# A change to a kernel

A Trainium2 kernel in raw Bass. Each change is traced through the code before it is run; then its result is given, and at the end why.

## The inputs

From the reference program:

~~~python
D_MODEL = 1024
BATCH = 1
SEQ = 512
DEPTH = 1
PLE_DIM = 256
MIX_WIDTH = D_MODEL
ATTN_WIDTH = MIX_WIDTH // 2
SGU_WIDTH = MIX_WIDTH - ATTN_WIDTH
HEAD_DIM = 64
N_ATTN_HEADS = ATTN_WIDTH // HEAD_DIM
N_SGU_GROUPS = 4
SGU_GROUP_DIM = SGU_WIDTH // N_SGU_GROUPS
SGU_CHUNK = 128
DILATION_PAIRS = ((128, 1), (512, 4), (2048, 16))
QBLK = 128
D_FF = ((8 * D_MODEL + 3 * 256 - 1) // (3 * 256)) * 256
PROJ_COLS = 3 * ATTN_WIDTH + 2 * SGU_WIDTH
EPS = 1e-6
NEG = -1e30
DEPTH_2 = 2
N_MIXERS = 2
N_A_LAYERS = (DEPTH_2 + 1) // 2
N_B_LAYERS = DEPTH_2 // 2
Q_BLOCK = 128
SB_HEADS = 16
SB_HEAD_DIM = D_MODEL // SB_HEADS
DSA_HEADS = 16
DSA_LATENT = 128
DSA_V_DIM = D_MODEL // DSA_HEADS
IDX_HEADS = 8
IDX_DIM = 64
TOPK_MAX = 256
DSA_IN = DSA_HEADS * DSA_LATENT + DSA_LATENT + IDX_HEADS * IDX_DIM + IDX_DIM + IDX_HEADS
NUM_BUCKETS = 32
MAX_DISTANCE = 128
FFN_DIM = 2816
CONV_W = 3
RMS_EPS = 1e-6
NEG_2 = -1e30
_drawn_inputs = setup_inputs
def setup_inputs(seed=0):
    out = dict(first_inputs(seed))
    for name, value in second_inputs(seed + 1).items():
        if name != "x":
            out[name + "_2"] = value
    return out
def setup_inputs(seed=0):
    import zlib
    import numpy as np
    out = dict(_drawn_inputs(seed))
    spreads = {}
    factors = {'sgu_ln_g': 3.478,
     'sgu_ln_b': 6.822,
     'b_pe_gate': 8.0,
     'ada_b_2': 6.372,
     'norm_mix_2': 6.356,
     'norm_ffn_2': 4.896,
     'dsa_q_norm_2': 8.0,
     'dsa_k_norm_2': 8.0,
     'rel_bias_2': 5.067,
     'ffn_conv_b_2': 8.0}
    for name, (base, spread) in spreads.items():
        noise = np.random.default_rng([zlib.crc32(name.encode()), seed]).standard_normal(out[name].shape)
        drawn = base * np.exp(spread * noise) if base else spread * noise
        out[name] = __import__('jax').numpy.asarray(drawn.astype(out[name].dtype))
    for name, factor in factors.items():
        out[name] = (out[name] * factor).astype(out[name].dtype)
    return out
~~~

## The kernel

This version passes the check below. Parts that the changes do not touch are left out, as marked.

~~~python
from contextlib import ExitStack
import math
import numpy as np
import concourse.bass as bass
from concourse import mybir
F32 = mybir.dt.float32
F32R = mybir.dt.float32r
BF16 = mybir.dt.bfloat16
U32 = mybir.dt.uint32
ACT = mybir.ActivationFunctionType
ALU = mybir.AluOpType
P = 128
S = 512
D = 1024
DC = D // P
TT = S // P
# ... lines 17 to 23 left out
D_HEADS, D_LAT, D_V = 16, 128, 64
# ... lines 25 to 31 left out
RAW = 4
SPLIT = 4
X_PARTS = 4
MOD = 6 * DC
# ... lines 36 to 44 left out
START, _n = {}, 0
for _name, _count in PHASES:
    START[_name] = _n
    _n += _count
N_BLOCKS = _n
# ... lines 50 to 76 left out
NORM_GROUPS = {"pre_mix": (8,), "sgu": (4,), "attn": (4,), "post_mix": (7, 1), "pre_ffn": (8,),
               "post_ffn": (6, 1, 1), "mix0": (7, 1), "ffn0": (7, 1), "mix1": (7, 1), "ffn1": (7, 1)}
NORM_CHUNKS = {name: sum(groups) for name, groups in NORM_GROUPS.items()}
HALVED = ("mix0", "ffn0", "mix1", "ffn1")
HALF = S // 2
HALF_PIECES = 4 + 2 * 4
# ... lines 83 to 89 stand in the diff
    NORM_INDEX[_name], SQUARE_AT[_name], GROUP_AT[_name], ADDED_AT[_name] = _n, _k, _g, _added
    if _name in HALVED:
        _pieces, _adds = (DOWN_PIECES, DOWN_PIECES - 2) if _name == "mix1" else (HALF_PIECES, HALF_PIECES - 1)
# ... lines 93 to 96 left out
    before = 0
# ... lines 98 to 101 left out
X_AT = {"post_mix": 0, "post_ffn": 5, "pe_gate": 13, "out2": 25, "down2": 37, "out3": 53, "down3": 65}
# ... lines 103 to 114 left out
def two_blocks(nc, x_in, p_in, vecs_in, stream_in, ada_in, consts_in, bias_in, onehot_in, rel_in,
               sgu_g_in, sgu_b_in, bs_in, ws_in, c_in, scratch, out):
    ctx = ExitStack()
    def sb(name, shape, dt=F32, stack=None):
        return (stack or ctx).enter_context(nc.sbuf_tensor(name, shape, dt))
    def sem(name):
        return ctx.enter_context(nc.semaphore(name))
    with ctx:
        x = sb("x", [P, DC, S])
        a_hi = sb("a_hi", [P, DC, S], F32R)
        a_lo = sb("a_lo", [P, DC, S], F32R)
# ... lines 126 to 131 stand in the diff
            y = sb("y", [P, DC, S], F32, first)
            bias = sb("bias", [P, DC, S], F32, first)
        with ExitStack() as second:
            soft = sb("soft", [P, 2 * DC, S], F32, second)
            ctx.push(second.pop_all())
        squares = sb("squares", [P, 2, S])
# ... lines 138 to 143 left out
        ident_b = sb("ident_b", [P, P], BF16)
        strict_b = sb("strict_b", [P, P], BF16)
        mods = sb("mods", [P, 2 * MOD])
# ... lines 147 to 159 stand in the diff
            sgu_g = sb("sgu_g", [P, P], F32, first)
# ... lines 161 to 166 stand in the diff
        with ExitStack() as first:
            cond = sb("cond", [P, D], F32, first)
        with ExitStack() as second:
            k_lat = sb("k_lat", [P, S], F32, second)
# ... lines 171 to 176 stand in the diff
        last_banks = two_banks[3]
        rstd_bank = bank[5]
        cond_bank = last_banks[:].rearrange("p n s -> p (n s)")
# ... lines 180 to 190 left out
        def f32(ap):
            return ap.bitcast(F32)
        raw_landed = [sem(f"raw_landed{j}") for j in range(RAW)]
# ... lines 194 to 196 left out
        block_done = sem("block_done")
# ... lines 198 to 208 left out
        sq_ready, sq_added, group_used = sem("sq_ready"), sem("sq_added"), sem("group_used")
        rms_ready, inverse_step, rstd_ready = sem("rms_ready"), sem("inverse_step"), sem("rstd_ready")
        scaled_ready, hi_ready, lo_ready, lo_pool_ready = sem("scaled_ready"), sem("hi_ready"), sem("lo_ready"), sem("lo_pool_ready")
        x_ready, x_pool_ready = sem("x_ready"), sem("x_pool_ready")
# ... lines 213 to 225 left out
        wi_rows, wi_ready, wi_taken = sem("wi_rows"), sem("wi_ready"), sem("wi_taken")
        tokens_done = sem("tokens_done")
        relu_ready, index_ready, index_added = sem("relu_ready"), sem("index_ready"), sem("index_added")
# ... lines 229 to 235 stand in the diff
            if name == "pe_gate" and n <= 0:
                return banks_free["act"], 4 + before["act"] + n
            if eng == "x":
                return x_ready, X_AT[name] + n
# ... lines 240 to 258 left out
        def pe_three_passes(pe, o, lhs_hi, lhs_lo, rhs_hi, rhs_lo, start, stop, **kw):
            pe.matmul(o, lhs_hi, rhs_hi, start=start, stop=False, **kw)
            pe.matmul(o, lhs_hi, rhs_lo, start=False, stop=False, **kw)
            return pe.matmul(o, lhs_lo, rhs_hi, start=False, stop=stop, **kw)
        HOLDS = 90
        def pe_tile(pe, name, j, i, first_bank=0, norm=None):
# ... lines 265 to 275 left out
            m.then_inc(block_done, 1)
        def pe_tile_pair(pe, name, j, chunks, high, low, start=True, stop=True, after=None):
# ... lines 278 to 281 left out
            for k in chunks:
                cols = slice(k * P, (k + 1) * P)
                pe.wait_ge(*high(k))
# ... lines 285 to 288 left out
                for o, s in tiles:
                    last = stop and k == chunks[-1]
                    m = pe.matmul(o[:], w_hi[:, s, cols], a_lo[:, k, :], start=False, stop=last, skip_group_check=True)
                    if last:
                        m.then_inc(block_done, 1)
                if after is not None:
                    after(k)
        def pe_first_gates(pe, name, norm):
            tiles = [(bank[j], (START[name] + j) % SPLIT) for j in range(4)]
            def products(those, chunks):
                for k in chunks:
                    cols = slice(k * P, (k + 1) * P)
                    pe.wait_ge(hi_ready, SPLIT_AT[norm] + k + 1)
                    for o, s in those:
                        pe.matmul(o[:], w_hi[:, s, cols], a_hi[:, k, :], start=k == 0, stop=False, skip_group_check=True)
                        pe.matmul(o[:], w_lo[:, s, cols], a_hi[:, k, :], start=False, stop=False, skip_group_check=True)
                    pe.wait_ge(*low_done(norm, k))
                    for o, s in those:
                        m = pe.matmul(o[:], w_hi[:, s, cols], a_lo[:, k, :], start=False, stop=k == DC - 1, skip_group_check=True)
                        if k == DC - 1:
                            m.then_inc(block_done, 1)
# ... lines 310 to 325 left out
        def pe_sum_half(pe, name, h):
            pe.wait_ge(sq_added, ADDED_AT[name] + (7, DOWN_PIECES - 2 if name == "mix1" else HALF_PIECES - 1)[h])
            if h:
                pe.wait_ge(scaled_ready, T_AT[name] + DC)
            for t in (2 * h, 2 * h + 1):
                m = pe.matmul(sum_columns(name)[:, t:t + 1], square_sum[:, GROUP_AT[name] % 2, t * P:(t + 1) * P], ones[:, 0:1],
                              start=t == 2 * h, stop=True, skip_group_check=True)
            m.then_inc(group_used, 1)
# ... lines 334 to 338 left out
        def pe_late_halves(pe, name, norm, summed=4):
            for h in range(2):
                for c in range(4, DC):
# ... lines 342 to 344 left out
                    if c % 2 == 0:
                        pe.wait_ge(x_ready, X_AT[name] + 2 * h + (c - 4) // 2 + 1)
                    for k in range(DC):
                        m = pe_three_passes(pe, late_tile(c, h), w_hi[:, s, k * P:(k + 1) * P], w_lo[:, s, k * P:(k + 1) * P],
                                            a_hi[:, k, tokens_of(h)], a_lo[:, k, tokens_of(h)], k == 0, k == DC - 1, skip_group_check=True)
                    m.then_inc(block_done if h else half_done, 1)
                    if h and c == summed:
# ... lines 352 to 358 stand in the diff
                sets = [(j, bank[j][:, tokens_of(h)], (START[name] + j) % SPLIT) for j in tiles]
                for k in chunks:
                    cols = slice(k * P, (k + 1) * P)
                    pe.wait_ge(hi_ready, SPLIT_AT[norm] + DC * h + k + 1)
                    for _, o, s in sets:
                        pe.matmul(o, w_hi[:, s, cols], a_hi[:, k, tokens_of(h)], start=k == 0, stop=False, skip_group_check=True)
                        pe.matmul(o, w_lo[:, s, cols], a_hi[:, k, tokens_of(h)], start=False, stop=False, skip_group_check=True)
                    pe.wait_ge(lo_ready, LOW_AT[norm] + DC * h + k + 1)
                    for _, o, s in sets:
                        m = pe.matmul(o, w_hi[:, s, cols], a_lo[:, k, tokens_of(h)], start=False, stop=k == DC - 1, skip_group_check=True)
                        if h and k == DC - 1:
# ... lines 370 to 381 stand in the diff
        def pe_tiles(pe, name, split=None, norm=None, done=0, end=None):
            n = COUNT[name] if end is None else end
# ... lines 384 to 386 left out
            if split == "attn":
# ... lines 388 to 417 left out
        def pe_first_values(pe):
            pe_begin(pe, "bv")
            pe.wait_ge(x_ready, X_AT["pe_gate"] + 8)
            for h in range(2):
                tokens = (2 * h, 2 * h + 1)
                if h:
                    pe.wait_ge(x_ready, X_AT["pe_gate"] + HALF_PIECES)
                for k in range(DC):
# ... lines 426 to 436 left out
                    for t in tokens:
                        m = pe.matmul(bank[t][:], a_lo[:, k, t * P:(t + 1) * P], hi, start=False, stop=k == DC - 1)
                        if t == TT - 1 and k2:
                            m.then_inc(block_done, 1)
# ... lines 441 to 446 left out
        def pe_token_tiles(pe, name, halves=1, split=None, between=None, first_half=0):
            if name != "v" and not first_half:
                pe_begin(pe, name)
            for h in range(first_half, halves):
                for b in range(4):
# ... lines 452 to 455 left out
                    for t, k2 in ([(t, k2) for k2 in range(2) for t in range(TT)] if first else
# ... lines 457 to 466 left out
                        if split and h == t == 0:
                            pe.wait_ge(*low_done(split, k))
                        m = pe_three_passes(pe, bank[t][:], xh, xl, hi, lo, k == 0, k == DC - 1)
                        if t == TT - 1 and k2:
                            m.then_inc(block_done, 1)
# ... lines 472 to 482 left out
        def pe_sum_group(pe, name, g):
            size, before = NORM_GROUPS[name][g], sum(NORM_GROUPS[name][:g])
            if size > 1:
                pe.wait_ge(sq_added, ADDED_AT[name] + before + size - g - 1)
# ... lines 487 to 499 left out
        def pe_norm(pe, name, first=0):
# ... lines 501 to 503 left out
        def pe_down_halves(pe, name, last, norm):
            for h in range(2):
                for n, c in enumerate(DOWN_ORDER):
                    if h:
                        pe.wait_ge(x_ready, X_AT[name] + n + 1)
                    for i in last:
                        s, j = (START[name] + i) % SPLIT, i % 4
                        m = pe_three_passes(pe, bank[c][:, tokens_of(h)], w_hi[:, s, c * P:(c + 1) * P], w_lo[:, s, c * P:(c + 1) * P],
                                            a_hi[:, j, tokens_of(h)], a_lo[:, j, tokens_of(h)], False, i == FC - 1, skip_group_check=True)
                        if h and n == DC - 1:
                            m.then_inc(block_done, 1)
                    if not h:
                        m.then_inc(half_done, 1)
                    elif n < DC - 1:
                        m.then_inc(down_done, 1)
# ... lines 519 to 525 stand in the diff
                hi, lo = (first_hi, first_lo) if start else (a_hi[:, j, :], a_lo[:, j, :])
                s = (START[name] + j) % SPLIT
                pe.wait_ge(split_ready, START[name] + 1 + i)
                pe.wait_ge(lo_ready, LOW_AT[name] + 1 + i)
                for c in (4, 5, 6, 7, 0, 1, 2, 3) if start else range(DC):
                    if start and c == 0:
                        pe_begin(pe, {"down1": "pe_proj", "down2": "qi", "down3": "end"}[name])
                    m = pe_three_passes(pe, bank[c][:], w_hi[:, s, c * P:(c + 1) * P], w_lo[:, s, c * P:(c + 1) * P],
                                        hi, lo, start, False, skip_group_check=True)
                    if c == (3 if start else DC - 1):
                        m.then_inc(block_done, 1)
# ... lines 537 to 548 left out
            for c in range(DC):
                for i in last:
# ... lines 551 to 553 left out
                    if c == DC - 1:
                        m.then_inc(block_done, 1)
# ... lines 556 to 701 left out
        def dve_pairs(v):
# ... lines 703 to 715 left out
            for t in range(2, TT):
                v.wait_ge(block_done, START["v"] + 4)
                v.tensor_scalar(big[:, 8 + t, :], bank[t][:], first_rstd[:, t:t + 1], None, ALU.mult).then_inc(banks_free["dve"], 1)
            for step in range(A_FIRST, n + A_TURN):
# ... lines 720 to 723 left out
                if step - 1 in A_GATING:
                    c = A_GATING.index(step - 1)
                    v.wait_ge(hi_ready, SPLIT_AT["sgu"] + c + 1)
                    v.tensor_tensor(a_lo[:, 4 + c, :], gating(c), f32(a_hi[:, 4 + c, :]), ALU.subtract).then_inc(lo_ready, 1)
# ... lines 728 to 738 left out
        def act_copy(a, u):
# ... lines 740 to 743 left out
            a.activation(y[:, u % 4, 0:cols], a_turned(u)[:, 0:cols], ACT.Copy).then_inc(a_sems["copied"], 1)
# ... lines 745 to 749 left out
        def act_pairs(a):
            n = len(a_units)
            def evacuate(c):
                a.wait_ge(a_sems["out"], 8 * c + 8)
                a.activation(big[:, c, :], bank[6 + c % 2][:], ACT.Copy).then_inc(a_sems["evac"], 1)
            for step in range(A_FIRST, n + A_TURN):
                if step < n:
                    act_exp(a, step)
                if step in A_GATING:
                    c = A_GATING.index(step)
                    a.wait_ge(scaled_ready, T_AT["sgu"] + c + 1)
                    a.activation(a_hi[:, 4 + c, :], gating(c), ACT.Copy).then_inc(hi_ready, 1)
# ... lines 762 to 767 left out
        D_STEPS = [(c, i) for c in range(D_HEADS // 2) for i in range(TT)]
        D_TURN, D_OUT = 2, 4
        D_NORM, D_COPY, D_EVACUATE = 1, 3, 5
        d_scores, d_masked, d_exp, d_rden, d_normed, d_turned, d_copied, d_out = (
            sem(f"d_{k}") for k in ("scores", "masked", "exp", "rden", "normed", "turned", "copied", "out"))
        def d_place(q):
            i = D_STEPS[q][1]
# ... lines 775 to 801 stand in the diff
                    pe.wait_ge(d_copied, q + 1)
                    if c >= 2 and i == 0:
                        pe.wait_ge(*low_done("dattn", c - 2))
# ... lines 805 to 818 left out
        def dve_attention(v):
            n = len(D_STEPS)
            for step in range(n + D_EVACUATE):
                if step < n:
                    c, i = D_STEPS[step]
                    cols = P * (i + 1)
                    for side in range(2):
                        h = 2 * c + side
                        v.wait_ge(d_scores, d_ready(step, side))
# ... lines 828 to 835 left out
                if 0 <= q < n:
# ... lines 837 to 841 left out
                    scores = d_place(q)
                    v.tensor_tensor(d_weights(tmp, q), scores, d_statistic(rden, q, n=2).unsqueeze(2).broadcast_to(list(scores.shape)),
                                    ALU.mult).then_inc(d_normed, 1)
# ... lines 845 to 850 stand in the diff
                q = step - D_COPY
                if 0 <= q < n:
# ... lines 853 to 855 left out
                    a.activation(d_weights(probs_t, q), d_place(q), ACT.Copy).then_inc(d_copied, 1)
                if step < n:
                    for side in range(2):
                        b = d_place(step)[:, side, :]
# ... lines 860 to 865 stand in the diff
                    a.wait_ge(d_out, q + 1)
                    a.activation(a_hi[:, c, :], out_bank(2 * c)[:], ACT.Copy).then_inc(hi_ready, 1)
# ... lines 868 to 885 left out
        def pe_dense(pe, name, i, b):
# ... lines 887 to 892 left out
            m.then_inc(block_done, 1)
        def pe_stick(pe):
            def logits(c, side, j, first):
                o, at = b_bank(side, j)
# ... lines 897 to 900 left out
            def mask(side, j):
                o, at = b_bank(side, j)
# ... lines 903 to 926 left out
            def turn(c):
                pe.wait_ge(b_weights, B_UNITS * (c + 1))
                for u in range(B_UNITS):
                    for side in range(2):
                        for j in range(TT):
                            if b_place(side, j)[0] != u:
                                continue
                            o, at = b_bank(side, j)
# ... lines 935 to 938 left out
            def outputs(c):
                copied(c + 1)
                pe.wait_ge(*freed("bqk", 2 * min(c + 2, B_PAIRS)))
                for j in range(TT):
                    for side in range(2):
                        u, at = b_place(side, j)
# ... lines 945 to 982 left out
        def dve_stick(v):
            def left(c, u):
                v.wait_ge(b_keep, B_UNITS * c + u + 1)
                for side in range(2):
                    for j in range(TT):
                        if b_place(side, j)[0] == u:
                            o, at = b_bank(side, j)
# ... lines 990 to 1084 left out
        def act_square(a, name, c, src):
            g, place, added = square_place(name, c)
            g += GROUP_AT[name]
            if place == 0:
                if g >= 2:
                    a.wait_ge(group_used, g - 1)
                dst = square_sum[:, g % 2, :]
            else:
                if added >= 2:
                    a.wait_ge(sq_added, added - 1)
                dst = square_buf(name, added)
            a.activation(dst, src, ACT.Square).then_inc(sq_ready, 1)
# ... lines 1097 to 1105 left out
        half_sum = bank[7]
        def scaled_half(c):
            return bank[(4, 6)[c % 2]][:, 0:HALF]
        def act_halves(a, update, name, shift):
            def square(p):
                c, cols = piece(p)
                added = ADDED_AT[name] + p - 1
                a.wait_ge(x_ready, X_AT[update] + p + 1)
                if p == 0:
                    dst = half_sum[:, cols]
                else:
                    a.wait_ge(sq_added, added - 1)
                    dst = squares[:, added % 2, cols]
                a.activation(dst, x[:, c, cols], ACT.Square).then_inc(sq_ready, 1)
            def high(h, c):
                a.wait_ge(scaled_ready, T_AT[name] + DC * h + c + 1)
                a.activation(a_hi[:, c, tokens_of(h)], scaled_half(c), ACT.Identity, bias=shift(c)).then_inc(hi_ready, 1)
            return square, high
        def act_halved_norm(a, update, name, shift):
            square, high = act_halves(a, update, name, shift)
# ... lines 1126 to 1137 left out
            for c in range(DC):
                high(1, c)
        def down_piece(p):
            return DOWN_ORDER[p % DC], tokens_of(p // DC)
        def down_added(name, p):
            return ADDED_AT[name] + p - 1 - (p > DC)
        def act_down_norm(a, update, name, shift):
# ... lines 1145 to 1169 stand in the diff
        def act_gate_norm(a):
            square, high = act_halves(a, "pe_gate", "mix0", lambda c: mod(0, 0, c))
            def gate(p):
                c, h = piece(p)[0], p // 4 - 1
                if h < 0:
                    a.wait_ge(block_done, START["pe_gate"] + p + 1)
                elif h == 0:
                    a.wait_ge(half_done, HALF_AT["pe_gate"] + p // 2 * 2 - 2)
                else:
                    a.wait_ge(block_done, START["pe_gate"] + p // 2 * 2 - 2)
# ... lines 1180 to 1215 left out
        def dve_inverse(v, steps, values, sums, width, rms_done, n):
            mean, a, b = (steps[:, k, :] for k in (1, 3, 4))
            result, r = values[:, 1, :], values[:, 2, :]
            v.tensor_scalar(mean, sums, 1.0 / width, EPS, ALU.mult, ALU.add).then_inc(inverse_step, 1)
# ... lines 1220 to 1226 left out
            v.scalar_tensor_tensor(result, b, 1.5, r, ALU.add, ALU.mult).then_inc(inverse_step, 1)
            v.wait_ge(inverse_step, 5 * n + 5)
        def dve_diag(v, name, add=True, wait=True):
# ... lines 1230 to 1236 left out
        def add_square(e, name, c):
            g, place, added = square_place(name, c)
            if place:
# ... lines 1240 to 1242 left out
                group = square_sum[:, (GROUP_AT[name] + g) % 2, :]
# ... lines 1244 to 1256 left out
        def write_low(e, sem_done, split, c, shift=None, first=0):
# ... lines 1258 to 1263 left out
        def dve_scale_split(v, name, split, chunks, srcs, gain, shift=None, first=0):
# ... lines 1265 to 1321 left out
        def _(sp):
# ... lines 1323 to 1329 left out
            def load(j, b):
                sp.wait_ge(split_ready, b - (RAW - 1))
# ... lines 1332 to 1337 left out
            for c in range(DC):
                sp.wait_ge(x_ready, X_AT["down3"] + c + 1)
# ... lines 1340 to 1342 left out
        def _(pool):
            def split(j, s, b, turn, wait=True):
                pool.wait_ge(raw_landed[j], turn * 16 + 16)
                if wait:
                    pool.wait_ge(block_done, b - (SPLIT - 1))
                pool.sem_inc(split_begun, 1)
                pool.tensor_scalar(w_hi[:, s, :], raw[:, j, :], 1.0, 1.0, ALU.mult, ALU.mult).then_inc(high_ready, 1)
                pool.wait_ge(high_ready, b + 1)
                pool.tensor_tensor(w_lo[:, s, :], raw[:, j, :], f32(w_hi[:, s, :]), ALU.subtract).then_inc(split_ready, 1)
            def split_stream(first, end):
                turns = (end - first) // RAW
                if turns:
                    with pool.Fori(0, turns) as r:
                        for j in range(first, first + RAW):
                            split(j % RAW, j % SPLIT, r * RAW + j, r + j // RAW)
                for b in range(first + turns * RAW, end):
                    split(b % RAW, b % SPLIT, b, b // RAW)
            pool.wait_ge(raw_landed[0], 16)
            pool.sem_inc(split_begun, 1)
            for n, (high, low) in enumerate(((half_high, half_ready), (high_ready, split_ready))):
                part = slice(n * S, (n + 1) * S)
                pool.tensor_scalar(w_hi[:, 0, part], raw[:, 0, part], 1.0, 1.0, ALU.mult, ALU.mult).then_inc(high, 1)
                pool.wait_ge(high, 1)
                pool.tensor_tensor(w_lo[:, 0, part], raw[:, 0, part], f32(w_hi[:, 0, part]), ALU.subtract).then_inc(low, 1)
            for b in range(1, SPLIT):
                split(b, b, b, 0, wait=False)
# ... lines 1369 to 1375 left out
            split_stream(START["gu1"] + SPLIT, START["out2"] + SPLIT)
            for k in POOL_LOWS["battn"]:
                halves_of_early(pool, k)
            split_stream(START["out2"] + SPLIT, START["qi"] + AHEAD)
            begun = START["qi"] + AHEAD
            for g in range(3):
# ... lines 1382 to 1387 stand in the diff
            split_stream(begun, START["out3"] + 1)
            pool.wait_ge(q_scaled_late, TT)
            pool.wait_ge(tables_landed, 32)
            pool.wait_ge(selected, TT)
            for n, (h, i) in enumerate(masked_units):
                cols = P * (i + 1)
# ... lines 1394 to 1403 stand in the diff
            for _ in range(HOLDS):
                pe.matmul(bank[5][:, 0:P], strict_b[:], strict_b[:], start=True, stop=True, skip_group_check=True)
            pe_token_tiles(pe, "z", split="pre_mix")
# ... lines 1407 to 1443 left out
            for b in range(2):
                s = (START["pe_proj"] + b) % SPLIT
                pe.wait_ge(split_ready, START["pe_proj"] + b + 1)
                for t in range(4):
# ... lines 1448 to 1452 left out
                    m.then_inc(*((pe_ready, 1) if t < 3 else (block_done, 1)))
# ... lines 1454 to 1456 left out
            pe_late_halves(pe, "pe_gate", "mix0", summed=5)
# ... lines 1458 to 1460 left out
            pe_tiles(pe, "out2", "battn", end=4)
            pe_late_halves(pe, "out2", "ffn0")
# ... lines 1463 to 1469 stand in the diff
                if first == 0:
                    pe.wait_ge(*freed("ki", 1))
# ... lines 1472 to 1480 left out
            def dq_block(g, b):
                i = 4 * g + b
                s = (START["dq"] + i) % SPLIT
                pe.wait_ge(split_ready, START["dq"] + i + 1)
                for t in range(TT):
                    if b == 0:
                        pe.wait_ge(*(freed("dq", 4 * (g - 1) + t + 1) if g else freed("lat", t // 3)))
# ... lines 1488 to 1493 left out
                    if t == TT - 1:
                        m.then_inc(block_done, 1)
                    if (i, t) in INDEX_PLACES:
                        index_scores(2 * INDEX_PLACES.index((i, t)))
            def turn_queries(g):
                if g == 0:
                    pe.wait_ge(relu_ready, 3 * IDX_HEADS)
                else:
                    pe.wait_ge(q_placed, 4 * g)
# ... lines 1503 to 1515 left out
            for i in range(D_HEADS):
# ... lines 1517 to 1523 left out
                if i == 1:
                    pe.wait_ge(inverse_step, 5 * INVERSE_LAT + 5)
                    pe_spread_rows(pe).then_inc(k_rstd_ready, 1)
# ... lines 1527 to 1545 left out
            pe_tiles(pe, "out3", "dattn", end=4)
# ... lines 1547 to 1550 left out
        def act_tile(a, name, n, b, dst, func=ACT.Copy, **kw):
            a.wait_ge(block_done, b + 1)
            a.activation(dst, bank[n % 4][:], func, **kw).then_inc(banks_free["act"], 1)
        def act_token_tile(a, name, h, t, dst, func=ACT.Copy, **kw):
# ... lines 1555 to 1729 left out
                act_tile(a, "qi", c, START["qi"] + c, big[:, 16 + c, :])
# ... lines 1731 to 1845 left out
        def dve_residual(v, update, layer, which, ready, norm=None):
# ... lines 1847 to 1868 left out
        def dve_half_steps(v, name, gain, shift):
# ... lines 1870 to 1879 left out
            def low(h, c):
                v.wait_ge(hi_ready, SPLIT_AT[name] + DC * h + c + 1)
                v.scalar_tensor_tensor(a_lo[:, c, tokens_of(h)], scaled_half(c), shift(c), f32(a_hi[:, c, tokens_of(h)]), ALU.add,
                                       ALU.subtract).then_inc(lo_ready, 1)
            return inverse, scale, low
        def dve_halved_norm(v, name, gain, shift, whole_tile, late_tiles):
            group = square_sum[:, GROUP_AT[name] % 2, :]
            def add_piece(p):
                added, cols = ADDED_AT[name] + p - 1, piece(p)[1]
                v.wait_ge(sq_ready, SQUARE_AT[name] + p + 1)
                v.wait_ge(sq_added, added)
                if p in (7, HALF_PIECES - 1):
                    v.wait_ge(group_used, GROUP_AT[name] - 1)
                    dst = group[:, cols]
                else:
                    dst = half_sum[:, cols]
                v.tensor_tensor(dst, half_sum[:, cols], squares[:, added % 2, cols], ALU.add).then_inc(sq_added, 1)
# ... lines 1897 to 1929 left out
        def dve_down_norm(v, update, name, layer, which, gain, shift):
            group = square_sum[:, GROUP_AT[name] % 2, :]
            def residual(p):
                c, cols = down_piece(p)
                if p < DC:
                    v.wait_ge(half_done, HALF_AT[update] + p + 1)
                else:
                    wait_down(v, 1, p - DC)
                v.scalar_tensor_tensor(x[:, c, cols], bank[c][:, cols], mod(layer, which, c), x[:, c, cols], ALU.mult,
                                       ALU.add).then_inc(x_ready, 1)
            def add(p):
# ... lines 1941 to 1947 stand in the diff
                if p > 1:
                    add(p - 1)
            residual(DC)
            add(DC - 1)
            residual(DC + 1)
            residual(DC + 2)
# ... lines 1954 to 1969 stand in the diff
            for c in range(DC):
                scale(1, c)
                if c:
# ... lines 1973 to 1975 left out
        def _(v):
            v.memset(strict_b[:], 0.0).then_inc(zeroed, 1)
            v.memset(big[BUCKETS:BUCKETS + 1, 21, SPAN - S:SPAN - S + D_HEADS], NEG).then_inc(masks_ready, 1)
            for c in range(DC):
                v.wait_ge(hi_ready, SPLIT_AT["pre_mix"] + c + 1)
                v.scalar_tensor_tensor(a_lo[:, c, :], x[:, c, :], vec("ln_pre_mix", c), f32(a_hi[:, c, :]), ALU.mult,
                                       ALU.subtract).then_inc(lo_ready, 1)
# ... lines 1983 to 1985 left out
            dve_diag(v, "pre_mix", add=False, wait=False)
# ... lines 1987 to 1989 left out
            def scaled_tile(name, c, dst, factor):
                v.wait_ge(block_done, START[name] + c + 1)
                v.scalar_tensor_tensor(dst, bank[c][:], factor, first_rows[:], ALU.mult, ALU.mult).then_inc(banks_free["dve"], 1)
# ... lines 1993 to 1998 left out
            for t in range(TT):
                v.wait_ge(*freed("z", t + 1))
                for g in range(GROUPS):
                    v.bn_stats(z_stat[:, 4 * t + g, :], big[:, 16 + t, g * P:(g + 1) * P]).then_inc(z_step, 1)
            v.wait_ge(first_spread, 1)
            gate_tile(0)
            for n in range(16):
                v.wait_ge(z_step, 16)
                v.bn_aggr(z_mv[:, n, :], z_stat[:, n, :]).then_inc(z_normed, 1)
            v.wait_ge(z_normed, 16)
            v.tensor_scalar(z_rstd[:], z_mv[:, :, 1], EPS, None, ALU.add).then_inc(z_step, 16)
            v.wait_ge(z_step, 32)
            v.reciprocal(z_rstd[:], z_rstd[:]).then_inc(z_step, 1)
# ... lines 2012 to 2015 left out
            for n in range(16):
# ... lines 2017 to 2020 left out
                v.tensor_scalar(zg, zg, z_mv[:, n, 0:1], z_rstd[:, n:n + 1], ALU.subtract, ALU.mult).then_inc(z_normed, 1)
# ... lines 2022 to 2137 left out
            for n in range(4):
                layer, which = n // 2, (1, 4)[n % 2]
                name = ("norm_mix_2", "norm_ffn_2")[n % 2]
                at = layer * MOD + which * DC
# ... lines 2142 to 2280 left out
        "qi": tile_blocks(dsa[:, o2:o3]), "ki": tile_blocks(np.concatenate([ki, dsa[:, o4:], ki[:, IDX_HEADS:]], axis=1)), "lat": tile_blocks(dsa[:, o1:o2]),
        "dq": token_blocks(dsa[:, 0:o1]), "uv": a["dsa_w_uv_2"][0].transpose(1, 0, 2).reshape(1, P, BLOCK),
        "out3": tile_blocks(a["dsa_w_out_2"][0]),
# ... lines 2284 to 2323 left out
~~~

## The check

Each version is built for the chip and then run in the instruction-level simulator with its race detector on. The run must end, and the outputs must be finite and agree with the reference within bounds. A version can fail by a data race, a semaphore race, a deadlock, NaN or inf, wrong values, a read of memory that it has not written, or a refusal by the build. The simulator fills memory that was never written with NaN and refuses most reads of bytes that still belong to an earlier tile. The race detector takes semaphore waits and drains, with what follows from them, as order. Queue order serves between TensorE's matmuls and transposes, except in the row-tile case below; on another engine it does not order a compute instruction's write after an earlier compute instruction's read, whatever the distance. It also counts as data races, when nothing orders them, two engines on one PSUM bank and 32-partition quadrant, reads included; two matmuls from different row tiles of one tiling mode into one bank and quadrant; and two Pool instructions in which different Q7 cores both read or both write the same 16 partitions, the cores being counted from each operand's start partition. A wait on an engine's compute instruction covers its earlier compute instructions. Most reads of SBUF or PSUM bytes last written under another tensor's name are refused, padding included.

## Change 1, to the kernel above

~~~diff
--- before.py
+++ after.py
@@ -83,7 +83,7 @@
 EARLY_SHARED = 2
 DOWN_ORDER = (5, 7, 4, 6, 0, 1, 2, 3)
 DOWN_PIECES = 2 * DC
-OUT3_SPLITS = (15, 21, 27)
+OUT3_SPLIT = 45
 GATES_SHARED = 3
 NORM_INDEX, SQUARE_AT, GROUP_AT, ADDED_AT, _k, _g, _added, _n = {}, {}, {}, {}, 0, 0, 0, 0
 for _name, _groups in NORM_GROUPS.items():
@@ -126,6 +126,8 @@
         raw = sb("raw", [P, RAW, BLOCK])
         w_hi = sb("w_hi", [P, SPLIT, BLOCK], F32R)
         w_lo = sb("w_lo", [P, SPLIT, BLOCK], F32R)
+        with ExitStack() as low_queries:
+            queries = sb("queries", [P, D_HEADS, S], F32R, low_queries)
         big = sb("big", [P, 24, S])
         tmp = sb("tmp", [P, 4, S])
         with ExitStack() as first:
@@ -147,13 +149,10 @@
         gains = sb("gains", [P, 4, DC])
         kq_gain = sb("kq_gain", [P, 1])
         ada_part = sb("ada_part", [P, ADA_TURN])
-        n_stat = 2 * D_HEADS * TT
+        n_stat = D_HEADS * TT
         neg_max = sb("neg_max", [P, n_stat])
         den = sb("den", [P, n_stat])
         rden = sb("rden", [P, n_stat])
-        z_stat = sb("z_stat", [P, 16, 6])
-        z_mv = sb("z_mv", [P, 16, 2])
-        z_rstd = sb("z_rstd", [P, 16])
         wi = sb("wi", [P, TT, IDX_HEADS])
         top8 = sb("top8", [P, 8])
         with ExitStack() as first:
@@ -161,6 +160,9 @@
             sgu_b = sb("sgu_b", [P, P], F32, first)
             bs = sb("bs", [P, GROUPS, P], F32, first)
             ws = sb("ws", [P, GROUPS, P], F32, first)
+            z_stat = sb("z_stat", [P, 16, 6], F32, first)
+            z_mv = sb("z_mv", [P, 16, 2], F32, first)
+            z_rstd = sb("z_rstd", [P, 16], F32, first)
         with ExitStack() as second:
             probs_t = sb("probs_t", [P, 4, S], F32, second)
             ctx.push(second.pop_all())
@@ -171,6 +173,8 @@
             not_selected = sb("not_selected", [P, TT, S], BF16, second)
             lat_hi = sb("lat_hi", [P, S], F32R, second)
             lat_lo = sb("lat_lo", [P, S], F32R, second)
+            k_hi = sb("k_hi", [P, S], F32R, second)
+            k_lo = sb("k_lo", [P, S], F32R, second)
             ctx.push(second.pop_all())
         two_banks = [ctx.enter_context(nc.psum_tensor(f"bank{i}", [P, 2, S], F32)) for i in range(0, 8, 2)]
         bank = [two_banks[i // 2][:, i % 2, :] for i in range(8)]
@@ -229,7 +233,8 @@
         lat_squared, lat_summed, qrms_ready = sem("lat_squared"), sem("lat_summed"), sem("qrms_ready")
         dq_done, q_squared, q_summed, q_scaled, q_scaled_late, q_turned, q_placed, q_placed_late = (
             sem(n) for n in ("dq_done", "q_squared", "q_summed", "q_scaled", "q_scaled_late", "q_turned", "q_placed", "q_placed_late"))
-        k_rstd_ready, k_scaled = sem("k_rstd_ready"), sem("k_scaled")
+        k_rstd_ready, k_scaled, k_rounded, k_split = sem("k_rstd_ready"), sem("k_scaled"), sem("k_rounded"), sem("k_split")
+        q_high_act, q_high_pool, q_split = sem("q_high_act"), sem("q_high_pool"), sem("q_split")
         lat_split, uv_ready, selected, top_step = sem("lat_split"), sem("uv_ready"), sem("selected"), sem("top_step")
         def freed(name, n):
             eng, before = FREED[name]
@@ -352,7 +357,7 @@
                         pe_sum_half(pe, norm, 0)
                     if h and c == summed + 1:
                         pe_spread_half(pe, norm, 0)
-        def pe_early_halves(pe, name, norm, update, pieces=(8, HALF_PIECES)):
+        def pe_early_halves(pe, name, norm, update, pieces=(8, HALF_PIECES), summed=(0, 5)):
             pe_begin(pe, name)
             pe.wait_ge(x_ready, X_AT[update] + pieces[0])
             def products(h, tiles, chunks):
@@ -370,12 +375,16 @@
                             m.then_inc(block_done, 1)
             pe.wait_ge(split_ready, START[name] + 2)
             products(0, (0, 1), range(DC))
-            pe_sum_half(pe, norm, 1)
+            if not summed[0]:
+                pe_sum_half(pe, norm, 1)
             pe.wait_ge(split_ready, START[name] + 4)
             pe.wait_ge(x_ready, X_AT[update] + pieces[1])
-            products(0, (2, 3), range(5))
+            if summed[0]:
+                products(0, (2, 3), range(summed[0]))
+                pe_sum_half(pe, norm, 1)
+            products(0, (2, 3), range(*summed))
             pe_spread_half(pe, norm, 1)
-            products(0, (2, 3), range(5, DC))
+            products(0, (2, 3), range(summed[1], DC))
             products(1, range(4), range(EARLY_SHARED))
             products(1, (0, 1), range(EARLY_SHARED, DC))
             products(1, (2, 3), range(EARLY_SHARED, DC))
@@ -519,7 +528,7 @@
                     if h and n == 3:
                         pe.wait_ge(x_ready, X_AT[name] + DC + 1)
                         pe_sum_half(pe, norm, 0)
-                    if h and n == 6:
+                    if h and n == 5:
                         pe_spread_half(pe, norm, 0)
         def pe_down(pe, name, n, norm=None, halved=None):
             def chunk(j, i, start=False):
@@ -775,27 +784,46 @@
             if i < 2:
                 return bank[i].rearrange("p (n s) -> p n s", n=2)[:, :, 0:P * (i + 1)]
             return two_banks[i - 1][:, :, 0:P * (i + 1)]
+        def d_scored(q):
+            i = D_STEPS[q][1]
+            return bank[0].rearrange("p (n s) -> p n s", n=2) if i == 0 else d_place(q)
         def d_ready(q, side):
             return 2 * q + (2 if D_STEPS[q][1] < 2 else side + 1)
         def d_weights(t, q):
             return t[:, 2 * (q % 2):2 * (q % 2) + 2, 0:P * (D_STEPS[q][1] + 1)]
         def d_statistic(t, q, side=0, n=1):
-            at = n_stat // 2 + 2 * q + side
+            at = 2 * q + side
             return t[:, at:at + n]
+        D_WHOLE = 2
+        def q_high(h):
+            return (a_hi, a_lo)[h % 2][:, h // 2, :]
+        def q_low(h):
+            return queries[:, h, :]
+        def d_width(i):
+            return P * max(i + 1, 2)
         def pe_attention(pe):
             n = len(D_STEPS)
+            pe.wait_ge(k_split, 1)
             for step in range(n + D_OUT):
                 if step < n:
                     c, i = D_STEPS[step]
                     cols = P * (i + 1)
+                    if i == 0 and c >= D_WHOLE:
+                        pe.wait_ge(q_split, 2 * (c - D_WHOLE) + 2)
                     if step >= TT:
                         pe.wait_ge(d_copied, step - TT + 1)
                     if step == TT - 1:
                         pe.wait_ge(q_placed, 14)
                         pe.wait_ge(q_placed_late, 2)
                     for side in range(2):
-                        pe.matmul(d_place(step)[:, side, :], big[:, 2 * c + side, i * P:(i + 1) * P], k_lat[:, 0:cols],
-                                  start=True, stop=True, skip_group_check=True).then_inc(d_scores, 1)
+                        h, queries_of = 2 * c + side, slice(i * P, (i + 1) * P)
+                        if c < D_WHOLE:
+                            m = pe.matmul(d_place(step)[:, side, :], big[:, h, queries_of], k_lat[:, 0:cols],
+                                          start=True, stop=True, skip_group_check=True)
+                        else:
+                            m = pe_three_passes(pe, d_scored(step)[:, side, :], q_high(h)[:, queries_of], q_low(h)[:, queries_of],
+                                                k_hi[:, 0:d_width(i)], k_lo[:, 0:d_width(i)], True, True, skip_group_check=True)
+                        m.then_inc(d_scores, 1)
                 q = step - D_OUT
                 if q >= 0:
                     c, i = D_STEPS[q]
@@ -845,6 +873,22 @@
                 q = step - D_EVACUATE
                 if q >= 0 and D_STEPS[q][1] == TT - 1:
                     dve_low_of_bank(v, "dattn", D_STEPS[q][0], out_bank(2 * D_STEPS[q][0]))
+        def query_placed(e, h):
+            e.wait_ge(*((q_placed_late, h - 13) if h >= 14 else (q_placed, h + 1)))
+        def act_query_high(a, c):
+            h = 2 * c
+            a.wait_ge(block_done, START["dq"] + D_HEADS)
+            query_placed(a, h)
+            a.activation(q_high(h), big[:, h, :], ACT.Copy).then_inc(q_high_act, 1)
+        def pool_split_queries(pool, c):
+            h = 2 * c
+            query_placed(pool, h + 1)
+            pool.wait_ge(block_done, START["dq"] + D_HEADS)
+            pool.tensor_scalar(q_high(h + 1), big[:, h + 1, :], 1.0, 1.0, ALU.mult, ALU.mult).then_inc(q_high_pool, 1)
+            pool.wait_ge(q_high_act, c - D_WHOLE + 1)
+            pool.tensor_tensor(q_low(h), big[:, h, :], f32(q_high(h)), ALU.subtract).then_inc(q_split, 1)
+            pool.wait_ge(q_high_pool, c - D_WHOLE + 1)
+            pool.tensor_tensor(q_low(h + 1), big[:, h + 1, :], f32(q_high(h + 1)), ALU.subtract).then_inc(q_split, 1)
         def act_attention(a):
             n = len(D_STEPS)
             for step in range(n + D_EVACUATE):
@@ -860,6 +904,8 @@
                         a.wait_ge(d_masked, d_ready(step, side))
                         a.activation(b, b, ACT.Exp, bias=d_statistic(neg_max, step, side),
                                      scale=-1.0, accum_out=d_statistic(den, step, side)).then_inc(d_exp, 1)
+                if step < n and D_STEPS[step][1] == TT - 1 and D_STEPS[step][0] + D_WHOLE < D_HEADS // 2:
+                    act_query_high(a, D_STEPS[step][0] + D_WHOLE)
                 q = step - D_EVACUATE
                 if q >= 0 and D_STEPS[q][1] == TT - 1:
                     c = D_STEPS[q][0]
@@ -1145,25 +1191,26 @@
             _, high = act_halves(a, update, name, shift)
             def square(p):
                 c, cols = down_piece(p)
-                a.wait_ge(x_ready, X_AT[update] + p + 1)
-                if p % DC == 0:
+                a.wait_ge(x_ready, X_AT[update] + p + 1 + (p == DC))
+                if p == 0:
                     a.wait_ge(group_used, GROUP_AT[name] - 1)
                     dst = square_sum[:, GROUP_AT[name] % 2, cols]
+                elif p == DC:
+                    dst = half_sum[:, cols]
                 else:
                     a.wait_ge(sq_added, down_added(name, p) - 1)
                     dst = squares[:, down_added(name, p) % 2, cols]
                 a.activation(dst, x[:, c, cols], ACT.Square).then_inc(sq_ready, 1)
             a.preload_act_table(ACT.Sqrt)
-            for p in range(DC + 2):
+            for p in range(DC):
                 square(p)
             act_rms(a, name, 0, half_columns(0))
-            for p in range(DC + 2, DC + 5):
+            for p in range(DC, DC + 3):
                 square(p)
-            for c in range(3):
+            for c in range(DC):
                 high(0, c)
-                square(DC + 5 + c)
-            for c in range(3, DC):
-                high(0, c)
+                if c < 5:
+                    square(DC + 3 + c)
             act_rms(a, name, 1, half_columns(1))
             for c in range(DC):
                 high(1, c)
@@ -1382,6 +1429,11 @@
                 ahead = START["dq"] + (11, 15, 17)[g]
                 split_stream(begun, ahead)
                 begun = ahead
+                if g == 0:
+                    pool.wait_ge(k_scaled, 1)
+                    pool.tensor_scalar(k_hi[:], k_lat[:], 1.0, 1.0, ALU.mult, ALU.mult).then_inc(k_rounded, 1)
+                    pool.wait_ge(k_rounded, 1)
+                    pool.tensor_tensor(k_lo[:], k_lat[:], f32(k_hi[:]), ALU.subtract).then_inc(k_split, 1)
                 pool.wait_ge(inverse_step, 5 * (INVERSE_Q + g) + 5)
                 for t in range(TT):
                     scale_queries(pool, g, t).then_inc(q_scaled, 1)
@@ -1394,10 +1446,11 @@
                 if n >= 4:
                     pool.wait_ge(d_masked, d_units.index(masked_units[n - 4]) + 1)
                 pool.tensor_tensor(table_buf(n)[:, 0:cols], d_table(h, cols), not_selected[:, i, 0:cols], ALU.add).then_inc(table_ready, 1)
-                if n in OUT3_SPLITS:
-                    b = START["out3"] + 1 + OUT3_SPLITS.index(n)
-                    split(b % RAW, b % SPLIT, b, b // RAW)
-            split_stream(START["out3"] + SPLIT, N_BLOCKS)
+                if n % 6 == 3 and D_WHOLE <= n // 6 + 1 < D_HEADS // 2:
+                    pool_split_queries(pool, n // 6 + 1)
+                if n == OUT3_SPLIT:
+                    split_stream(START["out3"] + 1, START["out3"] + 2)
+            split_stream(START["out3"] + 2, N_BLOCKS)
         @block.tensor
         def _(pe):
             pe.wait_ge(zeroed, 1)
@@ -1463,7 +1516,7 @@
             pe_early_halves(pe, "gu2", "ffn0", "out2")
             pe_tiles(pe, "gu2", done=4)
             pe_down(pe, "down2", 1, halved="mix1")
-            pe_early_halves(pe, "qi", "mix1", "down2", (DC + 6, DOWN_PIECES))
+            pe_early_halves(pe, "qi", "mix1", "down2", (DC + 6, DOWN_PIECES), (3, 7))
             pe_tiles(pe, "ki")
             INDEX_PLACES = [(1, 0), (1, 1), (1, 2), (1, 3), (2, 0), (2, 1), (2, 2), (2, 3), (3, 0), (5, 1), (5, 2), (5, 3)]
             def index_scores(first):
@@ -1941,7 +1994,9 @@
                 added, cols = down_added(name, p), down_piece(p)[1]
                 v.wait_ge(sq_ready, SQUARE_AT[name] + p + 1)
                 v.wait_ge(sq_added, added)
-                v.tensor_tensor(group[:, cols], group[:, cols], squares[:, added % 2, cols], ALU.add).then_inc(sq_added, 1)
+                source = group if p < DC else half_sum
+                v.tensor_tensor((half_sum if DC < p < DOWN_PIECES - 1 else group)[:, cols], source[:, cols], squares[:, added % 2, cols],
+                                ALU.add).then_inc(sq_added, 1)
             inverse, scale, low = dve_half_steps(v, name, gain, shift)
             for p in range(DC):
                 residual(p)
@@ -1954,16 +2009,16 @@
             inverse(0)
             residual(DC + 3)
             add(DC + 1)
-            add(DC + 2)
+            residual(DC + 4)
             v.wait_ge(rstd_ready, NORM_INDEX[name] + 1)
             for c in range(DC):
                 scale(0, c)
-                if c < 4:
-                    residual(DC + 4 + c)
+                if c in (0, 2, 4):
+                    residual(DC + 5 + c // 2)
                 if c:
                     low(0, c - 1)
-                if 0 < c < 6:
-                    add(DC + 2 + c)
+                if c > 1:
+                    add(DC + c)
             low(0, DC - 1)
             inverse(1)
             v.wait_ge(rstd_ready, NORM_INDEX[name] + 2)
~~~

### Trace

1. Hunks in the diff's order.
- `OUT3_SPLITS` (three blocks) becomes `OUT3_SPLIT = 45`.
- `queries` [P,16,512] F32R is opened and closed before `big`, so it takes `big`'s first 32 KiB.
- `n_stat` goes from 128 to 64. `z_stat`, `z_mv` and `z_rstd` move into the region shared with `probs_t`.
- `k_hi` and `k_lo` are added, 4 KiB.
- New semaphores: `k_rounded`, `k_split`, `q_high_act`, `q_high_pool`, `q_split`.
- `pe_early_halves` gains `summed`; the spread in `pe_down_halves` moves from n == 6 to n == 5.
- Attention from pair 2 uses three F32R passes, and i == 0 widens to 256 columns in bank 0.
- Helpers on ACT and Pool split the queries into `a_hi`/`a_lo` and `queries`.
- The mix1 down norm accumulates half 1 in `half_sum` (bank 7), with reordered ACT and DVE loops.
- Pool makes `k_hi`/`k_lo`. `qi` gets `summed=(3, 7)`.

2. Space. `queries` adds nothing, since `big` (48 KiB) covers it. The statistics shrink by 3·64·4 = 768 B. The z tensors take 384+128+64 = 576 B in `first`: 512+512+2048+2048+576 = 5696 B, under `probs_t`'s 8192. `k_hi`/`k_lo` add 4096. Net growth is 2752 B. Some allocations are left out, so the total cannot be formed; a small risk stays.

3. Do the moved z tensors collide with `probs_t`? They sit at bytes 5120–5695, next to `ws` (ending at 5120), and slot 2 of `probs_t` (4096–6143) already covers part of `ws`. `z_mv` and `z_rstd` are read by the `tensor_scalar` that normalises `zg`, early in layer 0. The writes of `probs_t` in view are those of `act_attention`, much later. Any earlier writer is left out.

4. Statistics. `at = 2 * q + side` with q up to 31 gives 0..63, inside 64. The old offset `n_stat // 2` was also 64, which suggests the first-layer attention stayed in the lower half; its index lines are left out.

5. Does the Pool loop reach n = 39 and 45? With masks only for i ≥ 2 there would be 32 units and PE would hang. `INDEX_PLACES` has 12 entries, each starting two index scores, and `relu_ready` is awaited at `3 * IDX_HEADS` = 24. Eight index heads times three blocks means blocks 1..3 are selected, hence 16·3 = 48 masked units, 6 per pair. n = 9, 15, 21, 27, 33, 39 give pairs 2..7, and n = 45 exists.

6. Is there a cycle between ACT, Pool and PE? For pair 2, ACT runs `act_query_high` at step 3, after `d_masked` of step 3, which needs tables n = 4, 5. Pool splits after n = 9, having waited for `d_masked` of unit 5 (step 3), and then waits for `q_high_act` ≥ 1. PE asks `q_split` ≥ 2 at step 8. For pair c, ACT needs tables up to 6(c−2)+5, and Pool is at 6(c−1)+3 and needs only `d_masked` of unit 6(c−1)−1, in pair c−2. At c = 7 Pool is at n = 39, and PE needs `q_split` 12 = 6·2. No cycle.

7. Does the alias race? `q_low(h)` is the same bytes as `big[:, h, :]`. Their readers are ACT's copy (waited through `q_high_act`) for even h, and Pool's `tensor_scalar` (waited through `q_high_pool`) for odd h. The `subtract` is elementwise on identical addresses. PE's score matmuls read `big` only for c < 2 (heads 0..3), and `queries` only for heads 4..15, after `q_split`, so no read crosses names. Placement is waited by `query_placed`: h = 14 gives late 1, h = 15 gives late 2, matching the 14 and 2 that PE awaits. The increments themselves are left out.

8. Are `a_hi[:, c]` and `a_lo[:, c]` free? Both writers wait for `START["dq"] + D_HEADS`, which covers the projection reads on PE. Later ACT overwrites `a_hi[:, c]` after `d_out`, whose PE instruction follows the scores. PE had waited for `q_split`, so Pool's reads are covered too. The lows of `dattn` follow the highs. All start at partition 0, so the Q7 cores keep their own partitions, and every Pool dependence on Pool has a semaphore wait.

9. Scores in PSUM. i = 0 writes [P,2,256] in bank 0: side 0 finishes its three passes before side 1's `start=True` clears the bank's bits, which the Trainium skill's PSUM page says clears bits and not data. Readers use 128 columns per side and wait for both sides through `d_ready`. Columns 128..255 are never read. i = 1 has width 256, i = 2 384, i = 3 512. The reuse wait on `d_copied` is kept. Both operands are F32R, written as F32R.

10. `k_hi`: Pool waits for `k_scaled`, with dq splits up to dq+10 already made, so PE can pass `i == 1` and signal `k_rstd_ready`. `k_rounded` orders the subtract. PE's wait on `k_split` also covers `k_lat`. The instruction that increments `k_scaled` is left out.

11. Block splits. `split_stream(out3+1, out3+2)` has turns = 0 and splits one block; then `split_stream(out3+2, N_BLOCKS)` continues. Block out3+3 waits for `block_done` ≥ out3, which is uv. No block is lost or doubled.

12. Down norm, counts. `down_added` gives 0..6 for p = 1..7 and 7..13 for p = 9..15, total 14 = `DOWN_PIECES - 2`. ACT's base p = 8 waits for x_ready +10, so DVE's residual 9, its read of bank 7, is over before ACT writes bank 7. Add 15 reads `half_sum` and writes the group, the slice PE sums.

13. Down norm, interleaving. DVE: residual 11, add 9, residual 12, then c = 0: residual 13; c = 2: residual 14, add 10; c = 3: add 11; c = 4: residual 15, add 12; up to c = 7: add 15. ACT: squares 8, 9, 10, then high 0, square 11, high 1, square 12, high 2, square 13, high 3, square 14, high 4, square 15. Square 12 needs add 10, which follows low(0,1), needing high 1, already issued. Square 13 needs add 11 after low(0,2) and high 2. Square 14 needs add 12 after high 3. Square 15 needs add 13 after high 4. Adds 14 and 15 find squares 14 and 15. No cycle.

14. Spread at n == 5. It needs inverse(0), which needs the rms, which needs the sum at n == 3, itself waiting for add 7 and residual 8. Before the `rstd_ready` wait DVE asks only for piece 12 (n = 4), signalled before the spread. Piece 13 is n = 5, also signalled.

15. Could the sum columns lie in bank 7? The other halved norms keep half 1 in `half_sum` while using the same `half_columns`, with PE summing half 0 meanwhile; such a layout would already collide. `scaled_half` uses banks 4 and 6, read by residuals 10 and 11 first.

16. `qi`: chunks 0..2, sum, 3..6, spread, 7; each chunk comes once and `start` falls only at k = 0. The sum's waits (14 adds, DC scales) are met by DVE without PE. The default `(0, 5)` reproduces the old order.

17. No fault is found. The riskiest access is the in-place write of `queries` over `big`; `pool.wait_ge(q_high_act, c - D_WHOLE + 1)` and the `q_high_pool` wait close it. What remains is in lines left out: the total space, the first-layer statistics indices and who increments `q_placed`. The forecast is a pass.

Verdict before the run: it passes the check (chance of passing: 80 in 100).

### Result

The version passed the check. It also gave the right result on a Trainium2 chip.

## Why change 1 passed

A near version deadlocked:

~~~text
DeadlockException: Deadlock detected!
simulate(): machine quiescent with 43 timeline(s) still parked — deadlock:
  core 0 I-11494: parked on SemWait { wait: SyncWait { sync_type: semaphore, id: 140, ant_name: Some("hi_ready"), wait_mode: sem_ge_imm, wait_value: Some(118), wait_reg: None }, receive_overhead_ns: 7 }
  core 0 I-12643: parked on SemWait { wait: SyncWait { sync_type: semaphore, id: 106, ant_name: Some("split_ready"), wait_mode: sem_ge_reg, wait_value: None, wait_reg: Some("SP_tmp_88") }, receive_overhead_ns: 0 }
[cut]
~~~

From that version to this one:

~~~diff
--- before.py
+++ after.py
@@ -2018,8 +2018,7 @@
                 if c:
                     low(0, c - 1)
-                if c > 2:
-                    add(DC - 1 + c)
+                if c > 1:
+                    add(DC + c)
             low(0, DC - 1)
-            add(DOWN_PIECES - 1)
             inverse(1)
             v.wait_ge(rstd_ready, NORM_INDEX[name] + 2)
~~~

The tightest place is the interleaving of the mix1 down norm between ACT and DVE. ACT runs `high(0, c)` and then `square(DC + 3 + c)`, whose wait is `a.wait_ge(sq_added, down_added(name, p) - 1)`. Square 12 follows high 1 and has relative index 10, so it needs nine adds: pieces 1 to 7, 9 and 10.

In the passing version `if c > 1: add(DC + c)` puts add 10 at c = 2, after `low(0, 1)`. That low needs only high 1, which ACT has already issued. Each later square keeps the same margin: square 13 needs add 11, square 14 add 12 and square 15 add 13.

The near version has `if c > 2: add(DC - 1 + c)`, so add 10 comes at c = 3, behind `low(0, 2)`. That low waits on `hi_ready` for high 2, while ACT issues high 2 only after square 12. Square 12 waits for add 10, so the two engines form a cycle. The message shows a park on `hi_ready` at 118, likely this low, and a `split_ready` wait, likely the SP loader held up behind it. The ACT wait on `sq_added` is not in the printed part.

The cycle rests on this: ACT and DVE each run their instructions in order, and a wait blocks those behind it.

The trace in hindsight. The forecast was right. Step 13 decided it: it ran both loops and placed add 10 at c = 2, before square 12's wait. Its order and needs recount correctly, as do the byte sums of step 2 and the counts of steps 5, 6 and 12. 

Steps 3, 4, 7 and 10 rested in part on left-out lines. Step 5 inferred the 48 masked units, and step 15 leaned on the layout of the other halved norms. The pass settles, for the simulator, the space total, the statistics indices, the placement increments and the bank 7 doubt. The correct chip result was also observed. Step 17 named the `queries` alias as riskiest; the near version shows that the add order was the tighter place, since moving adds 10 to 14 one loop turn later deadlocks.

To carry over. When adds and squares of a two-buffer norm are re-interleaved with scale, high and low steps on ACT and DVE, compute for each square the add that its wait needs, and check that no low ahead of that add needs a high queued behind the square.
